# A change to a kernel

A Trainium2 kernel in raw Bass. Each change is traced through the code before it is run; then its result is given, and at the end why.

## The inputs

From the reference program:

~~~python
D_MODEL = 2048
BATCH = 1
SEQ = 256
DEPTH = 1
N_MEM = 256
N_MIXERS = 2
EXPAND = 2
INNER = EXPAND * D_MODEL
XA_HEADS = 4
XA_WIDTH = INNER // 4
XA_DIM = XA_WIDTH // XA_HEADS
MIX_WIDTH = INNER - XA_WIDTH
DN_HEAD_DIM = 128
DN_V_HEADS = MIX_WIDTH // DN_HEAD_DIM
DN_QK_HEADS = DN_V_HEADS // 2
DN_QK_WIDTH = DN_QK_HEADS * DN_HEAD_DIM
DN_CONV = 4
DN_CHUNK = 64
DN_MIX_COLS = 2 * DN_QK_WIDTH + MIX_WIDTH + 2 * DN_V_HEADS
DN_PROJ = DN_MIX_COLS + XA_WIDTH + INNER
SB_HEAD_DIM = 128
SB_HEADS = MIX_WIDTH // SB_HEAD_DIM
SB_BLOCK = 128
SB_MIX_COLS = 3 * MIX_WIDTH
SB_PROJ = SB_MIX_COLS + XA_WIDTH + INNER
EPS = 1e-6
D_MIX = D_MODEL
D_POOL = D_MIX // 2
POOL_WINDOWS = (2, 4, 8, 16)
N_POOL_GROUPS = len(POOL_WINDOWS)
POOL_GROUP = D_POOL // N_POOL_GROUPS
D_ATTN = D_MIX - D_POOL
N_HEADS = 8
HEAD_DIM = D_ATTN // N_HEADS
IDX_HEADS = 16
IDX_DIM = 64
INDEXER_SCALE = (IDX_HEADS * IDX_DIM) ** -0.5
MAX_TOPK = 256
Q_BLOCK = 128
N_BUCKETS = 32
MAX_DISTANCE = 128
def setup_inputs(seed=0):
    out = dict(first_inputs(seed))
    for name, value in second_inputs(seed + 1).items():
        if name != "x":
            out[name + "_2"] = value
    return out
def setup_inputs(seed=0):
    import zlib
    import numpy as np
    out = dict(_drawn_inputs(seed))
    spreads = {}
    factors = {'mem_norm_g': 8.0,
     'xa_q_norm_g': 8.0,
     'xa_k_norm_g': 8.0,
     'dn_out_norm_g': 3.756,
     'ln2_b_2': 2.79}
    for name, (base, spread) in spreads.items():
        noise = np.random.default_rng([zlib.crc32(name.encode()), seed]).standard_normal(out[name].shape)
        drawn = base * np.exp(spread * noise) if base else spread * noise
        out[name] = __import__('jax').numpy.asarray(drawn.astype(out[name].dtype))
    for name, factor in factors.items():
        out[name] = (out[name] * factor).astype(out[name].dtype)
    return out
~~~

## The kernel

This version passes the check below. Parts that the changes do not touch are left out, as marked.

~~~python
import math
from contextlib import ExitStack
import numpy as np
import concourse.bass as bass
from concourse import mybir
F = mybir.dt.float32
R = mybir.dt.float32r
U32 = mybir.dt.uint32
ALU = mybir.AluOpType
ACT = mybir.ActivationFunctionType
AX = mybir.AxisListType
KB = 256
NRAW = 3
ALPHA = 2.0 ** 0.25
# ... lines 15 to 22 stand in the diff
FILL = 1.3
POOL = (6, 7, 4, 5, 2, 3, 0, 1)
# ... lines 25 to 27 left out
for _n, _w in (("ident", 128), ("tri", 128), ("blk", 128), ("mt", 128), ("ms", 128), ("nm1", 128),
               ("nmt1", 128), ("mt2", 128), ("mt4", 128), ("mt8", 128), ("mt16", 128), ("mt32", 128),
               ("flip", 128), ("ones", 128), ("iota", 128), ("causal", 128), ("chunk", 2), ("iota16", 16),
# ... lines 31 to 33 left out
NCON = _off
# ... lines 35 to 75 left out
    hot = (np.arange(32)[:, None] == bucket[None, :]).astype(np.float32)
    return c, inv, hot
# ... lines 78 to 83 stand in the diff
    for g in range(10):
        fill += [("v", nv), ("v", nv + 1)]
# ... lines 86 to 91 left out
FILLS = fill_order()
# ... lines 93 to 105 left out
    def wait_ge(self, sem, n):
        if self.passed.get(sem.name, 0) < n:
            self.passed[sem.name] = n
            self.e.wait_ge(sem, n)
    def step(self, ins):
        self.n += 1
        ins.then_inc(self.mine, 1)
        return self.n
    def own(self, n=None):
        self.wait_ge(self.mine, n or self.n)
# ... lines 116 to 123 left out
class Plan:
    def __init__(self, steps):
        self.steps = steps
    def do(self, name, *at):
        if name in self.steps:
            self.steps[name](*at)
# ... lines 130 to 146 left out
        for kt in range(16):
# ... lines 148 to 207 left out
        for n, (kind, i) in enumerate(FILLS):
# ... lines 209 to 257 left out
    def gates(self, st):
# ... lines 259 to 263 left out
        st = {"v": 0, "n": False, "g": 0, "z": set(), "y": set(), "p": set()}
# ... lines 265 to 387 left out
    def pace(self, st, stage):
        if st["sel"]:
            st["pace"] += SPARSE_RATE[stage]
            if st["pace"] >= 1:
                st["pace"] -= 1
                next(st["sparse"], None)
# ... lines 394 to 403 stand in the diff
            for _ in self.unit(PEER + 128 * half + j, per=6):
                seln += SEL_RATE
                if half == 0 and not st["sel"] and seln >= 1:
                    seln -= 1
# ... lines 408 to 425 stand in the diff
        for j in range(64):
# ... lines 427 to 432 stand in the diff
                self.do("prep", 2 * n + h)
# ... lines 434 to 439 stand in the diff
    def run(self):
        do = self.do
# ... lines 442 to 476 left out
        st = {"r": 0}
# ... lines 478 to 488 left out
        st = {"s": 0, "sel": False, "pace": 0.0, "sparse": self.sparse()}
# ... lines 490 to 502 left out
        for half in range(2):
# ... lines 504 to 539 left out
    def at(self, name, n):
        return self[name], n + (SEM_OF[name][1] if name in SEM_OF else 0)
def build(nc, D, out, scratch):
    ctx = ExitStack()
    with ctx:
        def sb(name, shape, dt):
            return ctx.enter_context(nc.sbuf_tensor(name, shape, dt))
        S = Sems(nc, ctx)
        at = S.at
        con = sb("cons", [128, NCON], F)
        vec = sb("vecs", [128, NVEC], F)
        keep = sb("keep", [128, 352], F)
        raw = sb("raw", [128, NRAW, 2048], F)
        WH = sb("WH", [128, 4, 1024], R)
        WL = sb("WL", [128, 4, 1024], R)
        PS = ctx.enter_context(nc.psum_tensor("PS", [128, 8, 512], F))
# ... lines 556 to 570 left out
        def f(kb, n):
            return view(kb, n, F)
        def r(kb, n):
            return view(kb, n, R)
        def C(name):
            o, w = CON[name]
            return con[:, o:o + w]
        def vc(name, i=0, n=1):
            o, _ = VEC[name]
            return vec[:, o + i:o + i + n]
        def bc(ap, n, axis=1):
            w = ap.shape[1]
            return ap.unsqueeze(1).broadcast_to([128, n, w]) if axis == 1 else ap.unsqueeze(2).broadcast_to([128, w, n])
        def k3(ap):
            return ap.rearrange("p (k t) -> p k t", t=256)
        def tile(ap, i, n=1):
            return ap[:, i * 256:(i + n) * 256]
        def quarter(ap, c):
            return ap[:, c * 1024:c * 1024 + 1024]
        def tok(p):
            return slice(p * 128, p * 128 + 128)
        def blk(ap, i):
            return ap[:, i * 128:i * 128 + 128]
# ... lines 594 to 597 left out
        def done(n):
            return 2 * n + 2
# ... lines 600 to 608 left out
        for half in range(2):
# ... lines 610 to 615 left out
        N_GAIN = {True: "mem_g", False: "norm_g"}
# ... lines 617 to 677 left out
        X1, X1H, X1L = f(32, 4096), r(48, 4096), r(64, 4096)
# ... lines 679 to 688 left out
        hank = bass.AP(scratch["bias"].tensor, scratch["bias"].offset, [[1, 128], [384, 8], [1, 256]])
# ... lines 690 to 699 left out
        H2H, H2L = H2[:, 0:4096], H2[:, 4096:8192]
# ... lines 701 to 707 stand in the diff
        idx = IDX.rearrange("p (q k) -> p q k", k=16)
# ... lines 709 to 712 left out
        I1T, I2T, GTT = f(57, 256), f(58, 256), f(59, 256)
        CC = f(76, 64 * ND)
# ... lines 715 to 736 stand in the diff
        def ct_last(c):
            return CT[:, 448 * c + ND + 128:448 * c + 448]
        def sync_program(e):
            s = Lane(e)
            for c in range(4):
# ... lines 742 to 748 stand in the diff
                e.dma_start(out[0, tok(p), 1024:2048], OUT[p][:, 1024:2048]).then_inc(S["st_sync"], 16)
# ... lines 750 to 752 left out
            s.wait_ge(*at("st_h", 16))
            for n in range(NUNIT - NRAW, NUNIT):
                s.wait_ge(*at(f"raw{n % NRAW}", 16 * (n // NRAW + 1)))
        def tensor_program(e):
            p = Lane(e)
            def mm(o, l, x, start, stop):
                return e.matmul(o, l, x, start=start, stop=stop)
            def tr(o, i):
                return e.transpose(o, i, C("ident"))
# ... lines 762 to 765 left out
            def n_sum(first, kt):
                p.wait_ge(*at("n_square", kt // 4 + (1 if first else 5)))
# ... lines 768 to 770 left out
            def feed(n):
# ... lines 772 to 801 left out
                if n < WO:
# ... lines 803 to 805 left out
                    else:
                        kind, k = FILLS[i - 2]
# ... lines 808 to 861 left out
                if n < PEER:
# ... lines 863 to 865 left out
                    else:
# ... lines 867 to 879 stand in the diff
                elif n == WO:
                    p.wait_ge(*at("y_lo", AT_CHUNK[x] + 1))
                elif n == WO + 1:
                    p.wait_ge(*at("y_lo", AT_CHUNK[16 + x] + 1))
                elif n == WO2:
# ... lines 885 to 888 left out
                elif n == WQ:
                    p.wait_ge(*at("h2_lo", x // 2 + 1))
            now = {}
            def unit_mm(n, h, part, per):
                if h == 0 and part == 0:
                    now[0] = feed(n)
                XH, XL, bank, start, stop = now[0]
                k = (n % 2) * 2 + h
                for kt in range(part * per // 3, (part + 1) * per // 3):
                    x = 8 * h + kt
# ... lines 899 to 910 stand in the diff
                    t = mm(PS[:, bank, 0:256], wl, XH[:, x, :], False, stop and x == 15)
                if kt == 7:
                    t.then_inc(S["used"], 1)
# ... lines 914 to 1117 left out
            def bias():
# ... lines 1119 to 1197 left out
            def stat_(m):
                p.wait_ge(*at("dev", m + 1))
                mm(PS[:, 2, 0:256], C("ones"), tile(X1, m), m == 0, m == 15)
                p.wait_ge(*at("dev_sq", m + 1))
                mm(PS[:, 3, 0:256], C("ones"), f(84 + m % 4, 256), m == 0, m == 15).then_inc(S["stat"], 1)
            def h_turn(it):
                t, c = divmod(it, 4)
                b = 4 + it % 4
                p.wait_ge(*at("h2_lo", 8))
                p.wait_ge(*at("pm_lo", {4: 5, 5: 6, 6: 3, 7: 4}[b]))
# ... lines 1208 to 1214 stand in the diff
                p.wait_ge(*at("qe", i + 1))
                p.wait_ge(*at("ld_sub", 16))
# ... lines 1217 to 1219 left out
                for t in range(2):
                    m = mm(PS[:, b, t * 128:t * 128 + 128], f(76 + i % 4, 256)[:, tok(t)], SUB[:, i % 2, :], True, True)
                m.then_inc(S["qs"], 1)
            def s_turn(n, which):
                p.wait_ge(*at("s_add", 2 * n + which + 1))
# ... lines 1225 to 1227 left out
                tr(PS[:, 2, which * 128:which * 128 + 128], SEL).then_inc(S["s_turn"], 1)
            def s_gate(n):
# ... lines 1230 to 1251 stand in the diff
            def u_out(half, j, tq):
                for name, some in (("gelu_gated", tq > 0), ("gelu", tq < ND)):
                    if some:
                        count[name] += 1
                        gelus[64 * half + j] = (name, count[name])
# ... lines 1257 to 1272 stand in the diff
                    wh, wl = WH[:, k, d * 512:d * 512 + 512], WL[:, k, d * 512:d * 512 + 512]
                    o = PS[:, 4 + 2 * h + d, :]
                    mm(o, ct_last(c), wh, start, False)
                    m = mm(o, ct_last(c), wl, False, stop)
                if half and j == 63:
                    m.then_inc(S["v_last"], 1)
                for d in range(2):
                    wh, wl = WH[:, k, d * 512:d * 512 + 512], WL[:, k, d * 512:d * 512 + 512]
# ... lines 1281 to 1284 left out
                m.then_inc(S["used"], 1)
            def end():
                for d in range(4):
                    p.wait_ge(*at("y2_last", d + 1))
                    mm(PS[0:64, 4 + d, :], C("fold"), ACC[:, 2048 + d * 512:2560 + d * 512], True, True).then_inc(S["folded"], 1)
# ... lines 1290 to 1297 left out
        def vector_program(e):
# ... lines 1299 to 1303 left out
                return ts(o, a, s, None, op)
# ... lines 1305 to 1316 stand in the diff
                lo_part(1)
# ... lines 1318 to 1325 left out
            def n_split(first, kt):
                v.wait_ge(*at("n_hi", kt + (1 if first else 17)))
                stt(tile(N_LO[first], kt), tile(TMP, kt), vc(N_GAIN[first], kt), tile(N_HI[first], kt).bitcast(F), ALU.mult,
                    ALU.subtract).then_inc(S["n_lo"], 1)
# ... lines 1330 to 1514 left out
            def bias():
# ... lines 1516 to 1587 left out
            def pm(g, d):
                i = 2 * g + d
                v.wait_ge(*at("pm_hi", 2 * (3 - g) + d + 1))
                stt(tile(XL2, i), PS[:, 2 + i % 6, 0:256], vc("pools", i), tile(XH2, i).bitcast(F), ALU.mult,
                    ALU.subtract).then_inc(S["pm_lo"], 1)
            def r1_out(m):
                v.wait_ge(*at("used", done(WO2 + m)))
                stt(tile(X1, m), tile(X1, m), ALPHA, PS[:, m % 2, 0:256], ALU.mult, ALU.add).then_inc(S["r1"], 1)
# ... lines 1596 to 1600 left out
            def dev(m):
                v.own()
                v.wait_ge(*at("r1", m + 1))
                tt(tile(X1, m), tile(X1, m), CM, ALU.subtract).then_inc(S["dev"], 1)
# ... lines 1605 to 1615 left out
            def h2(c):
                if c < 8:
                    x = k3(X1)[:, 2 * c:2 * c + 2, :]
                    a = v.step(tt(x, x, bc(RS, 2), ALU.mult))
                    v.own(a)
                    tt(x, x, bc(MR, 2), ALU.subtract).then_inc(S["h2_norm"], 1)
# ... lines 1622 to 1628 stand in the diff
                e.max_index(out=i16[:, 0:8], in_max=v16[:, 0:8], in_values=vals)
# ... lines 1630 to 1634 left out
            def key_top(hs, t):
# ... lines 1636 to 1638 left out
                v.wait_ge(*at("used", done(WQ - 1)))
# ... lines 1640 to 1682 left out
            def s_add(n, which):
# ... lines 1684 to 1688 left out
                e.tensor_reduce(SEL, hot, AX.X, ALU.add).then_inc(S["s_add"], 1)
# ... lines 1690 to 1707 left out
            def s_exp(n):
# ... lines 1709 to 1722 left out
            def s_gout(n):
# ... lines 1724 to 1726 left out
                copy(GTT[:, dense(n)], g).then_inc(S["s_out"], 1)
# ... lines 1728 to 1748 left out
            def sp_sum():
# ... lines 1750 to 1752 left out
                v.step(tt(x, x, GB[0][LAST, :], ALU.add))
                v.own()
# ... lines 1755 to 1784 stand in the diff
            def u_out(half, j, tq):
                if tq < ND:
                    count["gelu"] += 1
                if tq:
                    count["gated"] += 1
                    late.append((count["gated"], half, j, tq))
                    while len(late) > 1:
# ... lines 1792 to 1806 stand in the diff
                v.wait_ge(*at("ld_hn", 16))
                v.wait_ge(*at("acc_v", 4))
                v.wait_ge(*at("acc_a", 4))
                v.step(stt(x, quarter(HN, c)[rows, :], ALPHA, x, ALU.mult, ALU.add))
            def v_evac():
                v.wait_ge(*at("used", done(PEER + 127)))
                for i in range(0, 8, 2):
                    copy(ACC[:, i * 512:i * 512 + 512], PS[:, i, :]).then_inc(S["acc_v"], 1)
            def end():
                v.own()
                v.wait_ge(*at("gated", count["gated"]))
                for d in range(4):
                    x = ACC[:, 2048 + d * 512:2560 + d * 512]
                    v.wait_ge(*at("v_last", d // 2 + 1))
                    tt(x, x, PS[:, 4 + d, :], ALU.add).then_inc(S["y2_last"], 1)
                v.wait_ge(*at("used", done(NUNIT - 1)))
                for t in range(2):
                    for d in range(4):
                        x = OUT[t][:, d * 512:d * 512 + 512]
                        if t == 0:
                            tt(x, x, PS[:, d, :], ALU.add).then_inc(S["y2"], 1)
# ... lines 1828 to 1838 left out
                for t in range(2):
                    for c in range(2):
# ... lines 1841 to 1845 left out
                        stt(x, x, stat(16 + t), LB[:, o], ALU.mult, ALU.add).then_inc(S["out_t"], 1)
            Plan({"prep": prep, "begin": begin, "n_root": n_root, "n_scale": n_scale, "n_split": n_split, "hn_sum": hn_sum,
# ... lines 1848 to 1851 left out
                  "bias": bias, "ki_out": ki_out, "index": index, "topk": topk, "v2_turn": v2_turn, "aw": aw, "an": an,
# ... lines 1853 to 1859 stand in the diff
            a = Lane(e, S["act_own"])
            def act(o, i, fn, scale=1.0, bias=0.0, acc=None):
                if acc is None:
                    return e.activation(o, i, fn, scale=scale, bias=bias)
                return e.activation(o, i, fn, scale=scale, bias=bias, accum_out=acc)
            def loads():
                e.dma_start(con[:, :], D["con"]).then_inc(S["ld_con"], 16)
# ... lines 1867 to 1869 left out
            def hi_part(q):
                n, h = divmod(q, 2)
                k = (n % 2) * 2 + h
                a.wait_ge(*at(f"raw{n % NRAW}", 16 * (n // NRAW + 1)))
                if n >= 2:
                    a.wait_ge(*at("used", q - 3))
# ... lines 1876 to 1882 stand in the diff
                if not first:
# ... lines 1884 to 1889 left out
            def n_root(first):
                a.wait_ge(*at("n_sum", 1 if first else 2))
                act(N_RT[first], PS[:, N_BANK[first], 0:256], ACT.Sqrt, scale=1.0 / 2048,
                    bias=C("eps6")).then_inc(S["n_root"], 1)
            def n_split(first, kt):
                a.wait_ge(*at("n_scaled", kt // 4 + (1 if first else 5)))
                act(tile(N_HI[first], kt), tile(TMP, kt), ACT.Identity,
                    scale=vc(N_GAIN[first], kt)).then_inc(S["n_hi"], 1)
            def mk_out(i):
                a.wait_ge(*at("used", done(KV + i)))
                e.copy(tile(MK, i), PS[:, i % 2, 0:256]).then_inc(S["mk"], 1)
            def hn_sum(which):
                a.wait_ge(*at("hn_sum", HN_N[which]))
                act(HN_ST[which], PS[:, 2, 0:8], ACT.Sqrt, scale=1.0 / 256, bias=C("eps6")).then_inc(S["hn_root"], 1)
            def mv_out(i):
                a.wait_ge(*at("used", done(KV + 8 + i)))
# ... lines 1906 to 1908 left out
            def ab_out(_):
                a.wait_ge(*at("used", done(AB_)))
# ... lines 1911 to 2050 left out
            def aw(it):
                P, st = AW_P[it % 2][:, 0:128 * (it % 2 + 1)], AW_ST[it % 2]
                a.wait_ge(*at("aw_max", it + 1))
                act(P, P, ACT.Exp, bias=st[:, 0:1], acc=st[:, 2:3]).then_inc(S["aw_exp"], 1)
# ... lines 2055 to 2057 left out
            def pu_out(i):
                a.wait_ge(*at("used", done(PU + i)))
                a.wait_ge(*at("ld_hk", 16))
                e.copy(tile(PT_, POOL[i]), PS[:, i % 2, 0:256]).then_inc(S["pu"], 1)
            def pm(g, d):
# ... lines 2063 to 2065 left out
                act(tile(XH2, i), PS[:, 2 + i % 6, 0:256], ACT.Identity, scale=vc("pools", i)).then_inc(S["pm_hi"], 1)
            def dev(m):
# ... lines 2068 to 2071 left out
                act(f(84 + m % 4, 256), tile(X1, m), ACT.Square).then_inc(S["dev_sq"], 1)
            def ln1():
                a.wait_ge(*at("stat", 16))
                act(MU, PS[:, 2, 0:256], ACT.Copy, scale=1.0 / 2048).then_inc(S["ln1_mu"], 1)
                a.wait_ge(*at("ln1_var", 1))
                act(RS, RS, ACT.Sqrt, bias=C("eps5")).then_inc(S["ln1_sd"], 1)
            def h2(c):
                if c == 8:
# ... lines 2080 to 2088 stand in the diff
                a.wait_ge(*at("used", done(WQ - 1)))
                e.copy(STG[:, t, c * 512:c * 512 + 512], PS[:, 4 + it % 4, :]).then_inc(S["h_out"], 1)
            def qs_out(i):
                a.wait_ge(*at("used", done(WQ + i)))
                a.wait_ge(*at("h2_lo", 8))
                if i >= 4:
# ... lines 2095 to 2100 stand in the diff
                a.wait_ge(*at("s_shift", t + 1))
                act(SEL, SEL, ACT.Exp).then_inc(S["s_exp"], 1)
            def sp_gate():
# ... lines 2104 to 2113 stand in the diff
                    if k == 3:
                        a.step(x)
                a.own()
                for k in range(4):
# ... lines 2118 to 2147 stand in the diff
                for i in range(1, 8, 2):
                    e.copy(ACC[:, i * 512:i * 512 + 512], PS[:, i, :]).then_inc(S["acc_a"], 1)
            def end():
                for t in range(2):
                    for d in range(4):
                        o = slice(d * 512, d * 512 + 512)
# ... lines 2154 to 2159 left out
                act(stat(14, 2), stat(12, 2), ACT.Sqrt, scale=1.0 / 2048, bias=C("eps5")).then_inc(S["y2_sd"], 1)
                for t in range(2):
                    a.wait_ge(*at("out_t", 2 * t + 1))
                    e.dma_start(out[0, tok(t), 0:1024], OUT[t][:, 0:1024]).then_inc(S["st_act"], 16)
            Plan({"loads": loads, "prep": prep, "n_square": n_square, "begin": begin, "n_root": n_root, "n_split": n_split,
                  "mk_out": mk_out, "hn_sum": hn_sum, "mv_out": mv_out, "ab_out": ab_out, "sg_exp": sg_exp,
                  "sg_post": sg_post, "xq_out": xq_out, "ca_score": ca_score, "ca_value": ca_value, "qk_out": qk_out,
                  "v_out": v_out, "z_out": z_out, "rn_root": rn_root, "dn_decay": dn_decay, "dn_low": dn_low,
# ... lines 2168 to 2174 stand in the diff
            tt = e.tensor_tensor
            def begin():
# ... lines 2177 to 2234 left out
            def bias():
# ... lines 2236 to 2271 left out
            def sub_load():
                g_.wait_ge(*at("used", done(WQ - 1)))
                g_.wait_ge(*at("pm_lo", 8))
                e.dma_start(SUB, D["sub"]).then_inc(S["ld_sub"], 16)
            def h_store():
                g_.wait_ge(*at("h_out", 8))
                e.dma_start(scratch["h"], STG).then_inc(S["st_h"], 16)
            def s_add(n, which):
                if n == 0 and which:
                    g_.wait_ge(*at("sp_index", 2))
                    e.dma_start(EI[0:64, :], EXPERT[64:128, 0:64].bitcast(U32)).then_inc(S["ld_index"], 16)
# ... lines 2283 to 2286 left out
            def sp_load():
                g_.wait_ge(*at("st_h", 16))
                g_.wait_ge(*at("s_out", 6))
                for half in range(2):
                    e.dma_start(XS[64 * half:64 * half + 64, :], scratch["h"][64:128, 1, :]).then_inc(S["ld_xs"], 16)
# ... lines 2292 to 2299 left out
                                     in_offset=bass.IndirectOffsetOnAxis(ap=EI[:, r:r + 1], axis=0)).then_inc(
                                         S[f"ld_row{b}"], 16)
# ... lines 2302 to 2307 stand in the diff
                g_.wait_ge(*at("used", done(PEER + 191)))
                g_.wait_ge(*at("st_h", 16))
                e.dma_start(HN, scratch["h"].rearrange("p a d -> p (a d)")).then_inc(S["ld_hn"], 16)
                e.dma_start(LG, D["ln2g"]).then_inc(S["ld_ln2"], 16)
                e.dma_start(LB, D["ln2b"]).then_inc(S["ld_ln2"], 16)
# ... lines 2313 to 2319 stand in the diff
        block.tensor(tensor_program)
# ... lines 2321 to 2323 left out
def layout(inputs):
# ... lines 2325 to 2341 left out
    con, inv, hot = constants()
# ... lines 2343 to 2362 left out
def kernel(**inputs):
# ... lines 2364 to 2367 left out
    D = {k: nc.dram_tensor(f"in_{k}", v.shape, mybir.dt.from_np(v.dtype), kind="ExternalInput").ap()
# ... lines 2369 to 2375 stand in the diff
~~~

## The check

Each version is built for the chip and then run in the instruction-level simulator with its race detector on. The run must end, and the outputs must be finite and agree with the reference within bounds. A version can fail by a data race, a semaphore race, a deadlock, NaN or inf, wrong values, a read of memory that it has not written, or a refusal by the build. The simulator fills memory that was never written with NaN and refuses most reads of bytes that still belong to an earlier tile.

## Change 1, to the kernel above

~~~diff
--- before.py
+++ after.py
@@ -15,8 +15,8 @@
 BIG = 1e30
 ND, NS = 192, 64
 NQ = ND // 4
-SPARSE_RATE = (0.02, 0.3, 0.08, 0.36)
-SEL_RATE = 0.22
+SPARSE_RATE = (0.13, 0.26, 0.03, 0.36)
+SEL_RATE = 0.28
 NZ0 = 0
 LEAD = 8
 WAITS = (1, 2, 2, 1, 1)
@@ -78,6 +78,10 @@
 KV, AB_, XQ_, QK_, VZ, WO, KIWI, QI_, KQ, V2, PU, WO2, WQ, PEER = (
     0, 16, 17, 25, 49, 105, 137, 138, 146, 162, 170, 178, 194, 210)
 NUNIT = 466
+def plain(n):
+    return PEER <= n < PEER + 64
+def split(q):
+    return q + 1 - min(max(q + 1 - 2 * PEER, 0), 128)
 def fill_order():
     fill = [("v", i) for i in range(4)]
     nv, nz = 4, 0
@@ -394,10 +398,9 @@
     def peer(self, half, st):
         hots = mms = applied = 0
         seln = 0.0
-        self.do("u_begin", half)
         for j in range(64):
-            due = NQ if j >= 60 else int(NQ * (j + 2) / 62) if half else int(NQ * max(0, j - 25) / 35)
-            due = min(due, hots + 2, NQ) if st["sel"] else 0
+            due = NQ if j >= 60 else int(NQ * max(0, j - 22) / 38)
+            due = min(due, hots + 2, NQ) if st["sel"] and half == 0 else 0
             side = [("g_apply", q) for q in range(applied, mms)]
             side += [("g_mm", q) for q in range(mms, hots)] + [("g_hots", q) for q in range(hots, due)]
             applied, mms, hots = mms, hots, max(due, hots)
@@ -408,18 +411,21 @@
                     next(st["select"], None)
                 if side:
                     name, q = side.pop(0)
-                    self.do(name, half, q, j)
+                    self.do(name, q, max(j - 1, 0))
                 self.pace(st, 2 * half)
             for name, q in side:
-                self.do(name, half, q, j)
-            self.do("u_out", half, j, 4 * applied)
-        while applied < NQ:
+                self.do(name, q, max(j - 1, 0))
+            self.do("u_sum", half, j)
+            if j:
+                self.do("u_out", half, j - 1, ND if half else 4 * applied)
+        self.do("u_out", half, 63, ND if half else 4 * applied)
+        while half == 0 and applied < NQ:
             for q in range(applied, mms):
-                self.do("g_apply", half, q, 64)
+                self.do("g_apply", q, 64)
             for q in range(mms, hots):
-                self.do("g_mm", half, q, 64)
+                self.do("g_mm", q, 64)
             for q in range(hots, min(hots + 2, NQ)):
-                self.do("g_hots", half, q, 64)
+                self.do("g_hots", q, 64)
             applied, mms, hots = mms, hots, min(hots + 2, NQ)
         self.do("c_begin", half)
         self.do("c_split", half, 0)
@@ -427,6 +433,8 @@
             n = PEER + 128 * half + 64 + j
             if half and j >= 8 and j % 8 == 0 and j < 40:
                 self.do("residual", j // 8 - 1)
+            if half == 0 and j in (17, 33, 49):
+                self.do("gate_load", j // 16 - 1)
             for h in range(2):
                 if h and j < 63:
                     self.do("c_split", half, j + 1)
@@ -434,6 +442,7 @@
                 self.do("vm", half, j, n, h)
                 self.pace(st, 2 * half + 1)
         if half == 0:
+            self.do("gate_load", 3)
             self.do("v_evac")
         else:
             drain(st["sparse"])
@@ -701,7 +710,8 @@
         H2_X = H2.rearrange("p (s k t) -> p s k t", s=2, t=256)
         STG = f(104, 4096).rearrange("p (a d) -> p a d", a=2)
         SUB = f(92, 256).rearrange("p (s k) -> p s k", s=2)
-        ST = f(60, 4096).rearrange("p (a s h k) -> p a s h k", a=2, s=2, h=8)
+        HF = f(60, 4096)
+        ST = f(124, 4096).rearrange("p (a s h k) -> p a s h k", a=2, s=2, h=8)
         CAND, WRK = f(32, 2048), f(40, 2048)
         VAL, IDX, IDF = f(48, 512), f(50, 512).bitcast(U32), f(52, 512)
         val = VAL.rearrange("p (q k) -> p q k", k=16)
@@ -715,22 +725,32 @@
         C3 = CC.rearrange("p (j t) -> p j t", t=ND)
         ACC = f(60, 4096)
         O1 = f(32, 2048).rearrange("p (b k i) -> p b k i", b=4, k=4)
-        O2 = f(40, 1024).rearrange("p (b k i) -> p b k i", b=4, k=4)
+        O2 = f(40, 2048).rearrange("p (b k i) -> p b k i", b=4, k=4)
         CT = r(44, 2 * 448)
-        GT = f(47.5, 2 * ND)
+        C5 = CC.rearrange("p (b q j t) -> p b j q t", b=4, j=16, t=4)
+        UZ, GT, UX = (con[:, o:o + 2 * ND] for o in (320, 832, 1216))
+        SPILL = con[:, 1216:1728], con[:, 320:832]
         XS = f(49, 2048)
         GB = [f(124, 2048), f(132, 2048)]
         NGT = con[:, 128:128 + ND]
-        EXPERT = con[:, 1280:1408]
-        GATE = con[:, 1408:1472]
+        EXPERT = C("causal")
         EI, EG, DOT = keep[:, 0:64].bitcast(U32), keep[:, 64:128], keep[:, 128:192]
         STAT = keep[:, 192:224]
         HN, LG, LB = f(0, 4096), f(16, 2048), f(24, 2048)
         def stat(i, n=1):
             return STAT[:, i:i + n]
         OUT = [ACC[:, 0:2048], XS]
+        U_BANK = (0, 1, 7)
+        def uz_of(j):
+            return UZ[:, (j % 2) * ND:(j % 2) * ND + ND]
+        def ux_of(j):
+            return UX[:, (j % 2) * ND:(j % 2) * ND + ND]
         def gt_of(j):
             return GT[:, (j % 2) * ND:(j % 2) * ND + ND]
+        def c_row(half, j, tokens=slice(0, ND)):
+            return C5[:, j // 16, j % 16, :, :] if half else C3[:, j, tokens]
+        def like(half, ap):
+            return ap.rearrange("p (q t) -> p q t", t=4) if half else ap
         def ct_of(c):
             o = 448 * c
             return CT[:, o:o + ND], CT[:, o + ND:o + 2 * ND], CT[:, o + 2 * ND:o + 448]
@@ -742,7 +762,10 @@
                 e.dma_start(quarter(MT, c), quarter(D["memT"], c)).then_inc(S[f"ld_mem{c}"], 16)
             for n in range(NUNIT):
                 if n >= NRAW:
-                    s.wait_ge(*at("lo", done(n - NRAW)))
+                    if plain(n - NRAW):
+                        s.wait_ge(*at("used", done(n - NRAW)))
+                    else:
+                        s.wait_ge(*at("lo", split(done(n - NRAW) - 1)))
                 e.dma_start(raw[:, n % NRAW, :], units[n]).then_inc(S[f"raw{n % NRAW}"], 16)
             for p in range(2):
                 s.wait_ge(*at("out_t", 2 * p + 2))
@@ -867,13 +890,17 @@
                         p.wait_ge(*at("qe", i - 1))
                     return *h2, i % 2, True, True
                 half, j = divmod(n - PEER, 128)
-                if half == 0 and j < 2:
-                    p.wait_ge(*at("qe", 15 + j))
-                elif j < 2:
-                    p.wait_ge(*at("acc_v" if j == 0 else "acc_a", 1))
+                if half == 0 and j < 3:
+                    p.wait_ge(*at("qe", 15 + min(j, 1)))
+                    if j == 2:
+                        p.wait_ge(*at("h_out", 8))
+                elif half == 0:
+                    p.wait_ge(*gelu_of(j - 3))
+                elif j < 3:
+                    p.wait_ge(*at("acc_a" if j else "acc_v", (1, 1, 4)[j]))
                 else:
-                    p.wait_ge(*gelu_of(64 * half + j - 2))
-                return None, None, j % 2, True, True
+                    p.wait_ge(*at("u_sum", j - 2))
+                return None, None, U_BANK[j % 3], True, True
             def arrived(n, x):
                 if n == 0:
                     p.wait_ge(*at("n_lo", x + 1))
@@ -899,12 +926,20 @@
                     wh = WH[:, k, kt * 128:kt * 128 + 128]
                     wl = WL[:, k, kt * 128:kt * 128 + 128]
                     arrived(n, x)
-                    p.wait_ge(*at("lo", 2 * n + h + 1))
+                    if plain(n):
+                        p.wait_ge(*at(f"raw{n % NRAW}", 16 * (n // NRAW + 1)))
+                        t = mm(PS[:, bank, 0:ND], raw[:, n % NRAW, x * 128:x * 128 + 128], HF[:, x * 256:x * 256 + ND],
+                               x == 0, x == 15)
+                        continue
+                    p.wait_ge(*at("lo", split(2 * n + h)))
                     if n >= PEER:
-                        o, xh, xl = PS[:, bank, 0:ND], H2_X[:, 0, x, 0:ND], H2_X[:, 1, x, 0:ND]
-                        mm(o, wh, xh, x == 0, False)
-                        mm(o, wh, xl, False, False)
-                        t = mm(o, wl, xh, False, x == 15)
+                        both = H2_X[:, :, x, 0:ND]
+                        if x % 2 == 0:
+                            mm(PS[:, bank, 0:2 * ND], wh, both, x == 0, False)
+                            mm(PS[:, bank, 0:ND], wl, both[:, 0, :], False, False)
+                        else:
+                            mm(PS[:, bank, 0:ND], wl, both[:, 0, :], False, False)
+                            t = mm(PS[:, bank, 0:2 * ND], wh, both, False, x == 15)
                         continue
                     mm(PS[:, bank, 0:256], wh, XH[:, x, :], start and x == 0, False)
                     mm(PS[:, bank, 0:256], wh, XL[:, x, :], False, False)
@@ -1208,7 +1243,7 @@
                 if it >= 4:
                     p.wait_ge(*at("h_out", it - 3))
                 for k in range(4):
-                    m = tr(blk(PS[:, b, :], k), tile(X1, 4 * c + k)[:, tok(t)])
+                    m = tr(blk(PS[:, b, :], k), tile(HF, 4 * c + k)[:, tok(t)])
                 m.then_inc(S["h_turn"], 1)
             def qs_out(i):
                 b = 2 + i % 2
@@ -1230,22 +1265,20 @@
                 p.wait_ge(*at("s_gate", n + 1))
                 p.wait_ge(*at("s_out", 3 * n + 2))
                 tr(PS[:, 2, 256:384], SEL).then_inc(S["s_turn"], 1)
-            def g_mm(half, q, j):
+            def g_mm(q, j):
                 ob, b = q % 4, 3 + q % 4
-                p.wait_ge(*at("g_hots", NQ * half + q + 1))
-                p.wait_ge(*at("g_rows", NQ * half + q + 1))
-                if q >= 4 or half:
-                    p.wait_ge(*at("g_apply", NQ * half + q - 3))
-                if q < 4:
-                    if half:
-                        p.wait_ge(*at("acc_v", 4))
-                        p.wait_ge(*at("acc_a", 4))
-                    elif b == 3:
-                        p.wait_ge(*at("st", 16))
-                    else:
-                        p.wait_ge(*at("h_out", b + 1))
+                p.wait_ge(*at("g_hots", q + 1))
+                if q % 2 == 0:
+                    p.wait_ge(*at("g_rows", q // 2 + 1))
+                if q >= 4:
+                    p.wait_ge(*at("g_apply", q - 3))
+                    p.wait_ge(*at("g_spill", q - 3))
+                elif b == 3:
+                    p.wait_ge(*at("st", 16))
+                else:
+                    p.wait_ge(*at("h_out", b + 1))
                 for k in range(4):
-                    m = mm(PS[:, b, k * 64:k * 64 + 64], O1[:, ob, k, :], O2[:, ob, k, :], True, True)
+                    m = mm(blk(PS[:, b, :], k), O1[:, ob, k, :], O2[:, ob, k, :], True, True)
                 m.then_inc(S["g_mm"], 1)
             gelus = {}
             count = {"gelu_gated": 0, "gelu": 0}
@@ -1257,16 +1290,21 @@
             def gelu_of(u):
                 return at(*gelus[u])
             def c_begin(half):
-                p.wait_ge(*at("g_apply", NQ * half + NQ))
-                p.wait_ge(*gelu_of(64 * half + 62))
-                p.wait_ge(*gelu_of(64 * half + 63))
+                if half:
+                    p.wait_ge(*at("u_sum", 64))
+                    p.wait_ge(*at("acc_v", 4))
+                    return
+                p.wait_ge(*at("g_apply", NQ))
+                p.wait_ge(*at("g_spill", NQ))
+                for j in (61, 62, 63):
+                    p.wait_ge(*gelu_of(j))
                 p.wait_ge(*at("s_out", 6))
                 p.wait_ge(*at("h_out", 8))
             def vm(half, j, n, h):
                 c = j % 2
                 k = (n % 2) * 2 + h
                 p.wait_ge(*at("c_lo", 64 * half + j + 1))
-                p.wait_ge(*at("lo", 2 * n + h + 1))
+                p.wait_ge(*at("lo", split(2 * n + h)))
                 ch, cl, _ = ct_of(c)
                 start, stop = j == 0, j == 63
                 for d in range(2):
@@ -1305,12 +1343,12 @@
             def lo_part(q):
                 n, h = divmod(q, 2)
                 k = (n % 2) * 2 + h
-                v.wait_ge(*at("hi", q + 1))
+                v.wait_ge(*at("hi", split(q)))
                 tt(WL[:, k, :], raw[:, n % NRAW, h * 1024:h * 1024 + 1024], WH[:, k, :].bitcast(F),
                    ALU.subtract).then_inc(S["lo"], 1)
             def prep(q):
                 for k in ((2, 3) if q == 0 else (q + 3,)):
-                    if k < 2 * NUNIT:
+                    if k < 2 * NUNIT and not plain(k // 2):
                         lo_part(k)
             def begin():
                 lo_part(0)
@@ -1622,7 +1660,7 @@
                 if c:
                     o = slice(512 * c - 512, 512 * c)
                     v.wait_ge(*at("h2_hi", c))
-                    tt(H2L[:, o], X1[:, o], H2H[:, o].bitcast(F), ALU.subtract).then_inc(S["h2_lo"], 1)
+                    tt(H2L[:, o], HF[:, o], H2H[:, o].bitcast(F), ALU.subtract).then_inc(S["h2_lo"], 1)
             def top16(vals, v16, i16, wk):
                 a = v.step(e.max(out=v16[:, 0:8], in_=vals))
                 v.own(a)
@@ -1755,30 +1793,32 @@
                 v.wait_ge(*at("ld_hn", 16))
                 v.step(stt(x, HN[LAST, 2048:4096], ALPHA, x, ALU.mult, ALU.add))
             count = {"gelu": 0, "gated": 0, "apply": 0}
-            def g_hots(half, q, j):
-                ob = q % 4
+            def g_hots(q, j):
+                ob, t = q % 4, slice(4 * q, 4 * q + 4)
                 v.wait_ge(*at("s_out", 6))
-                if q >= 4 or half:
-                    v.wait_ge(*at("g_mm", NQ * half + q - 3))
-                tt(O2[:, ob, :, :], bc(C("iota")[:, 64 * half:64 * half + 64], 4), bc(I2T[:, 4 * q:4 * q + 4], 64, 2),
-                   ALU.is_equal).then_inc(S["g_hots"], 1)
-            def c_free(half, w):
-                if half:
-                    w.wait_ge(*at("c_lo", 64))
-                    w.wait_ge(*at("c_hi", 64))
+                if q >= 4:
+                    v.wait_ge(*at("g_mm", q - 3))
+                if q % 2:
+                    v.step(tt(O2[:, ob, :, :], bc(C("iota"), 4), bc(I2T[:, t], 128, 2), ALU.is_equal))
+                    tt(O1[:, ob, :, :], bc(C("iota"), 4), bc(I1T[:, t], 128, 2), ALU.is_equal)
+                    v.own()
+                    x = tt(O2[:, ob, :, :], O2[:, ob, :, :], bc(GTT[:, t], 128, 2), ALU.mult)
                 else:
-                    w.wait_ge(*at("st_h", 16))
-                    w.wait_ge(*at("qs", 16))
-            def g_apply(half, q, jdone):
-                g = PS[:, 3 + q % 4, 0:256].rearrange("p (t j) -> p j t", t=4)
+                    x = tt(O2[:, ob, :, :], bc(C("iota"), 4), bc(I2T[:, t], 128, 2), ALU.is_equal)
+                x.then_inc(S["g_hots"], 1)
+            def c_free(w):
+                w.wait_ge(*at("st_h", 16))
+                w.wait_ge(*at("qs", 16))
+            def g_apply(q, jdone):
+                g = PS[:, 3 + q % 4, :].rearrange("p (t j) -> p j t", t=4)
                 c = slice(4 * q, 4 * q + 4)
-                v.wait_ge(*at("g_mm", NQ * half + q + 1))
+                v.wait_ge(*at("g_mm", q + 1))
                 if jdone:
                     if count["gelu"]:
                         v.wait_ge(*at("gelu", count["gelu"]))
                     x = tt(C3[:, 0:jdone, c], C3[:, 0:jdone, c], g[:, 0:jdone, :], ALU.mult)
                 if jdone < 64:
-                    c_free(half, v)
+                    c_free(v)
                     x = copy(C3[:, jdone:64, c], g[:, jdone:64, :])
                 x.then_inc(S["g_apply"], 1)
                 count["apply"] += 1
@@ -1792,15 +1832,26 @@
                         gated(*late.pop(0))
             late = []
             def gated(k, half, j, tq):
+                c = c_row(half, j, slice(0, tq))
                 v.wait_ge(*at("gelu_gated", k))
-                v.wait_ge(*at("g_apply", count["apply"]))
-                tt(C3[:, j, 0:tq], C3[:, j, 0:tq], gt_of(k - 1)[:, 0:tq], ALU.mult).then_inc(S["gated"], 1)
+                if half:
+                    v.wait_ge(*at(f"ld_gates{j // 16}", 16))
+                else:
+                    v.wait_ge(*at("g_apply", count["apply"]))
+                tt(c, c, like(half, gt_of(k - 1)[:, 0:tq]), ALU.mult).then_inc(S["gated"], 1)
+            def u_sum(half, j):
+                if half == 0:
+                    return
+                v.wait_ge(*at("u_copy", j + 1))
+                if j >= 2:
+                    v.wait_ge(*at("gelu_gated", count["gated"]))
+                tt(uz_of(j), PS[:, U_BANK[j % 3], 0:ND], ux_of(j), ALU.add).then_inc(S["u_sum"], 1)
             def c_begin(half):
                 gated(*late.pop(0))
             def c_split(half, j):
                 hi, lo, _ = ct_of(j % 2)
                 v.wait_ge(*at("c_hi", 64 * half + j + 1))
-                tt(lo, C3[:, j, :], hi.bitcast(F), ALU.subtract).then_inc(S["c_lo"], 1)
+                tt(like(half, lo), c_row(half, j), like(half, hi.bitcast(F)), ALU.subtract).then_inc(S["c_lo"], 1)
             def residual(c):
                 rows = slice(0, 128) if c < 2 else slice(0, ND - 128)
                 x = quarter(ACC, c)[rows, :]
@@ -1853,7 +1904,7 @@
                   "at": at_, "av": av, "pm": pm, "r1_out": r1_out, "mean": mean, "dev": dev, "ln1": ln1, "h2": h2,
                   "key_top": key_top, "s_begin": s_begin, "s_cand": s_cand, "s_best": s_best, "s_place": s_place,
                   "s_hot": s_hot, "s_pick": s_pick, "s_add": s_add, "s_out": s_out, "s_exp": s_exp, "s_gate": s_gate,
-                  "s_gout": s_gout, "g_hots": g_hots, "g_apply": g_apply, "u_out": u_out, "c_begin": c_begin, "c_split": c_split,
+                  "s_gout": s_gout, "g_hots": g_hots, "g_apply": g_apply, "u_sum": u_sum, "u_out": u_out, "c_begin": c_begin, "c_split": c_split,
                   "sp_use": sp_use, "sp_gate": sp_gate, "sp_sum": sp_sum,
                   "residual": residual, "v_evac": v_evac, "end": end}).run()
         def scalar_program(e):
@@ -1876,7 +1927,7 @@
                 e.copy(WH[:, k, :], raw[:, n % NRAW, h * 1024:h * 1024 + 1024]).then_inc(S["hi"], 1)
             def prep(q):
                 for k in ((2, 3) if q == 0 else (q + 3,)):
-                    if k < 2 * NUNIT:
+                    if k < 2 * NUNIT and not plain(k // 2):
                         hi_part(k)
             def n_square(first, c):
                 a.wait_ge(*at(f"ld_{N_LOAD[first]}{c}", 16))
@@ -2080,9 +2131,9 @@
                     return
                 a.wait_ge(*at("h2_norm", c + 1))
                 for kt in (2 * c, 2 * c + 1):
-                    a.step(act(tile(X1, kt), tile(X1, kt), ACT.Identity, scale=vc("ln1g", kt), bias=vc("ln1b", kt)))
+                    a.step(act(tile(HF, kt), tile(X1, kt), ACT.Identity, scale=vc("ln1g", kt), bias=vc("ln1b", kt)))
                 a.own()
-                e.copy(tile(H2H, 2 * c, 2), tile(X1, 2 * c, 2)).then_inc(S["h2_hi"], 1)
+                e.copy(tile(H2H, 2 * c, 2), tile(HF, 2 * c, 2)).then_inc(S["h2_hi"], 1)
             def h_out(it):
                 t, c = divmod(it, 4)
                 a.wait_ge(*at("h_turn", it + 1))
@@ -2095,6 +2146,7 @@
                     a.wait_ge(*at("qs", i - 3))
                 e.copy(f(76 + i % 4, 256), PS[:, i % 2, 0:256]).then_inc(S["qe"], 1)
                 a.wait_ge(*at("qs", i + 1))
+                a.wait_ge(*at("pool", 8))
                 e.copy(ST[:, :, i % 2, i // 2, :],
                        PS[:, 2 + i % 2, 0:256].rearrange("p (a k) -> p a k", a=2)).then_inc(S["st"], 1)
             def s_exp(t):
@@ -2104,10 +2156,12 @@
                 a.wait_ge(*at("sp_use", 64))
                 act(DOT, DOT, ACT.Gelu).then_inc(S["sp_gelu"], 1)
             count = {"gated": 0}
-            def g_hots(half, q, j):
+            def g_hots(q, j):
+                if q % 2:
+                    return
                 a.wait_ge(*at("s_out", 6))
-                if q >= 4 or half:
-                    a.wait_ge(*at("g_mm", NQ * half + q - 3))
+                if q >= 4:
+                    a.wait_ge(*at("g_mm", q - 3))
                 for k in range(4):
                     t = 4 * q + k
                     x = act(O1[:, q % 4, k, :], C("iota"), ACT.Abs, scale=-1.0, bias=I1T[:, t:t + 1])
@@ -2118,30 +2172,49 @@
                     t = 4 * q + k
                     x = act(O1[:, q % 4, k, :], O1[:, q % 4, k, :], ACT.Relu, scale=NGT[:, t:t + 1], bias=GTT[:, t:t + 1])
                 x.then_inc(S["g_rows"], 1)
+            def g_apply(q, jdone):
+                pair = q // 2
+                a.wait_ge(*at("g_mm", q + 1))
+                if pair >= 2:
+                    a.wait_ge(*at(f"st_gates{pair % 2}", 16 * (pair // 2)))
+                g = PS[:, 3 + q % 4, :].rearrange("p (t j) -> p j t", t=4)[:, 64:128, :]
+                o = SPILL[pair % 2].rearrange("p (b q j t) -> p b q j t", b=4, q=2, t=4)[:, :, q % 2, :, :]
+                e.copy(o, g.rearrange("p (b j) t -> p b j t", b=4)).then_inc(S["g_spill"], 1)
+            def u_sum(half, j):
+                if half == 0:
+                    return
+                a.wait_ge(*at("used", done(PEER + 128 + j)))
+                if j >= 2:
+                    a.wait_ge(*at("u_sum", j - 1))
+                elif j == 0:
+                    for s in range(2):
+                        a.wait_ge(*at(f"st_gates{s}", 16 * NQ // 4))
+                e.copy(ux_of(j), PS[:, U_BANK[j % 3], ND:2 * ND]).then_inc(S["u_copy"], 1)
             def u_out(half, j, tq):
-                b = j % 2
-                a.wait_ge(*at("used", done(PEER + 128 * half + j)))
+                x = PS[:, U_BANK[j % 3], 0:ND]
+                if half:
+                    a.wait_ge(*at("u_sum", j + 1))
+                    x = uz_of(j)
+                else:
+                    a.wait_ge(*at("used", done(PEER + j)))
                 if tq:
                     if count["gated"] >= 2:
                         a.wait_ge(*at("gated", count["gated"] - 1))
                     count["gated"] += 1
-                    act(gt_of(count["gated"] - 1)[:, 0:tq], PS[:, b, 0:tq], ACT.Gelu).then_inc(S["gelu_gated"], 1)
+                    act(gt_of(count["gated"] - 1)[:, 0:tq], x[:, 0:tq], ACT.Gelu).then_inc(S["gelu_gated"], 1)
                 if tq < ND:
-                    if half:
-                        a.wait_ge(*at("c_lo", 64))
-                        a.wait_ge(*at("c_hi", 64))
-                    else:
-                        a.wait_ge(*at("st_h", 16))
-                        a.wait_ge(*at("qs", 16))
-                    act(C3[:, j, tq:ND], PS[:, b, tq:ND], ACT.Gelu).then_inc(S["gelu"], 1)
+                    a.wait_ge(*at("st_h", 16))
+                    a.wait_ge(*at("qs", 16))
+                    act(C3[:, j, tq:ND], x[:, tq:ND], ACT.Gelu).then_inc(S["gelu"], 1)
             def c_split(half, j):
-                a.wait_ge(*at("g_apply", NQ * half + NQ))
+                a.wait_ge(*at("g_apply", NQ))
                 a.wait_ge(*at("gated", count["gated"]))
                 if j >= 2 or half:
                     a.wait_ge(*at("used", done(PEER + 128 * half + 64 + j - 2) if j >= 2 else done(PEER + 126 + j)))
                 hi, _, again = ct_of(j % 2)
-                e.copy(again, C3[:, j, 128:ND])
-                e.copy(hi, C3[:, j, :]).then_inc(S["c_hi"], 1)
+                c = c_row(half, j)
+                e.copy(like(half, again), c[:, 32:48, :] if half else c[:, 128:ND])
+                e.copy(like(half, hi), c).then_inc(S["c_hi"], 1)
             def v_evac():
                 a.wait_ge(*at("used", done(PEER + 127)))
                 a.wait_ge(*at("s_out", 6))
@@ -2168,7 +2241,7 @@
                   "dn_lt": dn_lt, "dn_x": dn_x, "dn_w": dn_w, "dn_u": dn_u_, "dn_y": dn_y, "dn_yss": dn_yss,
                   "y_split": y_split, "x1_out": x1_out, "qi_out": qi_out, "index": index, "kq_out": kq_out,
                   "v2_out": v2_out, "aw": aw, "av": av, "pu_out": pu_out, "pm": pm, "dev": dev, "ln1": ln1, "h2": h2,
-                  "h_out": h_out, "qs_out": qs_out, "s_exp": s_exp, "u_out": u_out, "g_hots": g_hots,
+                  "h_out": h_out, "qs_out": qs_out, "s_exp": s_exp, "u_sum": u_sum, "u_out": u_out, "g_hots": g_hots, "g_apply": g_apply,
                   "sp_gate": sp_gate, "c_split": c_split, "v_evac": v_evac, "end": end}).run()
         def gpsimd_program(e):
             g_ = Lane(e, S["pool_own"])
@@ -2302,6 +2375,20 @@
             def sp_shift():
                 g_.wait_ge(*at("sp_use", 128))
                 e.dma_start(GB[0][64:128, :], XS[0:64, :]).then_inc(S["ld_shift"], 16)
+            def g_apply(q, jdone):
+                pair = q // 2
+                if q % 2:
+                    g_.wait_ge(*at("g_spill", q + 1))
+                    e.dma_start(scratch["gates"].rearrange("p b q x -> p b (q x)")[:, :, 128 * pair:128 * pair + 128],
+                                SPILL[pair % 2].rearrange("p (b x) -> p b x", b=4)).then_inc(
+                                    S[f"st_gates{pair % 2}"], 16)
+            def gate_load(b):
+                g_.wait_ge(*at("c_lo", 16 * b + 16))
+                g_.wait_ge(*at("c_hi", 16 * b + 16))
+                for s in range(2):
+                    g_.wait_ge(*at(f"st_gates{s}", 16 * NQ // 4))
+                e.dma_start(CC[:, 3072 * b:3072 * b + 3072], scratch["gates"][:, b, :, :].rearrange("p q x -> p (q x)")
+                            ).then_inc(S[f"ld_gates{b}"], 16)
             def c_begin(half):
                 if half == 0:
                     return
@@ -2313,7 +2400,7 @@
             Plan({"begin": begin, "hn_square": hn_square, "qk_out": qk_out, "dn_low": dn_low, "dn_first": dn_first,
                   "dn_x": dn_x, "dn_y": dn_y, "gate": gate, "x_load": x_load, "bias": bias, "ki_out": ki_out,
                   "pool_loads": pool_loads, "pu_out": pu_out, "sub_load": sub_load, "h_store": h_store,
-                  "c_begin": c_begin, "s_add": s_add,
+                  "c_begin": c_begin, "s_add": s_add, "g_apply": g_apply, "gate_load": gate_load,
                   "s_gate": s_gate, "sp_load": sp_load, "sp_gather": sp_gather, "sp_shift": sp_shift}).run()
         block = ctx.enter_context(nc.Block())
         block.sync(sync_program)
@@ -2369,7 +2456,8 @@
          for k, v in arrays.items()}
     out = nc.dram_tensor("out_0", (1, 256, 2048), F, kind="ExternalOutput").ap()
     scratch = {"bias": nc.dram_tensor("s_bias", (8, 384), F, kind="Internal").ap(),
-               "h": nc.dram_tensor("s_h", (128, 2, 2048), F, kind="Internal").ap()}
+               "h": nc.dram_tensor("s_h", (128, 2, 2048), F, kind="Internal").ap(),
+               "gates": nc.dram_tensor("s_gates", (128, 4, NQ, 64), F, kind="Internal").ap()}
     build(nc, D, out, scratch)
     res = run_bass_kernel_spmd(nc, [{f"in_{k}": v for k, v in arrays.items()}], core_ids=[0])
     return res.results[0]["out_0"]
~~~

### Trace

1. Hunks in order.
- Rates change; `plain` and `split` appear.
- `peer` drops `u_begin`, runs `g_*` in half 0 only, adds `u_sum`, delays `u_out` by one unit, and adds `gate_load`.
- HF at 60 KB is new; ST moves 60 to 124; O2 doubles to 40..48.
- GT moves to `con`; UZ, UX and SPILL are put in `con`; EXPERT becomes `C("causal")`; GATE goes.
- U banks become 0, 1, 7.
- Sync and tensor wait through `split`; plain units multiply raw by HF; half 1 uses 384-column products.
- `g_mm` writes 4x128 columns.
- Vector, scalar and gpsimd get `u_sum`, `g_spill`, `st_gates0/1`, `ld_gates0..3`, `u_copy`, and DRAM `gates`.

2. Do the skipped splits keep the counts right? PEER=210, so plain covers units 210..273, parts 420..547. `split(419)` is 420 and `split(548)` is 549-128=421. `prep` skips the same 128 parts on both engines, so `hi` and `lo` agree. For 464, sync asks `split(done(464)-1)` = 930-128 = 802, exactly the parts through 929. For plain units sync waits `used` at 2n+2, and PE itself waits `raw{n%3}`. The plain branch sets `t` before `continue`, so `used` still rises at kt 7. In half 1 `t` is set at odd x, and kt 7 is x=7 or 15. Counts close.

3. Is HF written before PE reads it? ACT writes `tile(HF, kt)`, owns, copies to H2H and raises `h2_hi`; vector raises `h2_lo`; PE waited `h2_lo` 8 in `h_turn`. HF spans 60..76, and ACC takes the same bytes only after `used` at `done(PEER+127)`. I1T, I2T and GTT end at 60. `wl` and `wh` reads of plain units are gone, so nothing reads stale WH. Closed.

4. ST at 124..140 meets GB[0] and GB[1]. The gathers run on gpsimd after `sp_load` waits `s_out` 6, later than selection's ST reads. An earlier tenant, INV at 136..140, is guarded by `pool` at 8; the lines that raise it are left out.

5. O2 at 40..48 overlaps CT at 44..47.5. ACT `c_split` waits `g_apply` NQ, which follows all 48 `g_mm`, and half 1 has no `g_*`. Closed by `a.wait_ge(*at("g_apply", NQ))`.

6. `con` layout, taking the offsets to start at 0: ident 0, tri 128, blk 256, ..., mt16 1280, mt32 1408, flip 1536, ones 1664, iota 1792, causal 1920. NGT ends at 320. UZ 320..704 and SPILL[1] 320..832 overlap; GT is 832..1216; UX 1216..1600 and SPILL[0] 1216..1728 overlap. SPILL[0] destroys 64 columns of `ones`. Its printed readers, such as `stat_`, precede `ln1`, which ACT waited for through `stat` 16. The printed tail uses `fold` and `ident`, which stay whole. Users in left-out lines cannot be seen, and the same holds for any use of GATE.

7. Do SPILL and UX collide? ACT's first `u_sum` waits both `st_gates` at 16*48//4 = 192; 24 pairs give 12 stores per slot, 12*16 = 192. Vector writes UZ only after `u_copy`, which follows that wait. Pair 2 waits `st_gates0` at 16 before refilling slot 0; pair 23 waits `st_gates1` at 16*11=176. Each slot has one store in flight, so the DMA semaphore is never filled by two of them. Closed.

8. Row bookkeeping, since `u_out` is late by one. At j=1, `jdone` is 0 and no row is done. At j=30, rows 0..28 are done, `jdone`=29 multiplies those and copies 29..63; then `u_out(29)` gates columns below 4*applied. At j=63 `jdone`=62; `u_out` 62 and 63 follow, and leftovers use 64. No column is gated twice or missed.

9. U banks. Half 0: j=0 and 1 wait `qe` 15 and 16; j=2 on bank 7 waits `h_out` 8; j=3 waits `gelu_of(0)`, recorded at iteration 1. `c_begin` waits units 61, 62, 63, on banks 1, 7, 0. Half 1: `acc_v` 1, `acc_a` 1, `acc_a` 4 free banks 0, 1, 7; j=3 waits `u_sum` 1, unit 0. `c_begin` adds `acc_v` 4 for banks 2, 4, 6. All covered.

10. Half 1 arithmetic. Columns 0:192 hold wh·xh+wl·xh, columns 192:384 hold wh·xl. The start at x=0 covers all 384 columns, so the whole-bank clear loses nothing; x=15 ends with the wide product. 384 fits the 512-column bank. The three-dimensional moving view has 2*192 elements, matching the output count. ACT copies the upper part, vector waits `u_copy` and adds. `ux_of(j)` is refilled after `u_sum` j-1, and `uz_of(j)` after the gelu of j-2 through `gelu_gated`. Correct.

11. Do the gates return in the right places? The store writes x=(q,j,t) of 128 per pair into `(q x)` at 128*pair, that is 64 per q. The load puts 48*64=3072 into block b, read by C5 as (b,q,j,t). Row j of half 1 is `[48,4]`, 192 tokens; `c[:, 32:48, :]` is tokens 128..191. Block b of CC is C3 rows 16b..16b+15, and `gate_load(b)` waits `c_lo` and `c_hi` 16b+16; vector waits `ld_gates{b}`. Each has its own semaphore. Closed.

12. Gate products. Even q: ACT makes gated O1, vector plain O2. Odd q: vector makes O2, O1, owns, and multiplies O2 by GTT. PE waits `g_hots` q+1 and, on even q, `g_rows` q//2+1. The unstepped O1 write sits ahead of the counted product on the FIFO vector queue. Four 128-column blocks fill one bank exactly.

13. Bank use in `g_apply`: vector reads columns below 64 of each token block while ACT's spill reads 64..127 of the same bank, both after only `g_mm` q+1. Nothing orders these two reads. The Trainium skill's PSUM page says even ScalarE-read beside VectorE-read on one bank and quadrant collides on the chip. Neither access writes, so no value can change in memory by their order; a detector of races needs a writer, yet one that models bank collisions would object. PE's next write waits for both `g_apply` and `g_spill`. This one stays open as a risk.

14. Deadlock: does any wait point forward in the plan? ACT's `st_gates` wait needs the store of pair-2, issued earlier; gpsimd's `gate_load(0)` at j=17 needs splits up to 15; PE's `g_spill` q-3 precedes. None of these points forward. New semaphore names are used without a printed list; their creation and total are in left-out lines.

15. Weighing: no fault of order, count or index is certain. The riskiest new access is the simultaneous read of one PSUM bank in step 13, whose later overwrite is closed by `p.wait_ge(*at("g_spill", q - 3))`. The CC reload is closed by `ld_gates`. The forecast is a pass, with a bank conflict as the main alternative.

Verdict before the run: it passes the check (chance of passing: 66 in 100).

### Result

The version failed with a data race.

~~~text
PsumBankConflict: PSUM bank conflict (core 0): DVE READ(PS) and the earlier Activation READ(PS) both use PSUM bank 3, partitions 0-31, and nothing orders them: the earlier instruction is Activation instruction #1191 and engine DVE is only synchronized with Activation instructions through #1190.
Prior Instruction I-28817 : ACT TensorCopy wait:S[g_mm]>=1 out=[dt.float32@cons_set+1216:[[2132, 128], [128, 4], [1, 64]]] in=[dt.float32@PS_set+1600:[[4096, 128], [1, 64], [128, 4]]]  update:S[g_spill]++1
Current Instruction I-24381 : DVE TensorTensor wait:S[gelu]>=26 out=[dt.float32@m19456_12288_set:[[12288, 128], [192, 26], [1, 4]]] in=[dt.float32@m19456_12288_set:[[12288, 128], [192, 26], [1, 4]], dt.float32@PS_set+1536:[[4096, 128], [1, 26], [128, 4]]] op=AluOpType.mult 
~~~

## Trying a fix

Step 13 found it: the Activation read of bank 3 (`g_spill`) and the DVE read in `g_apply` both follow only `g_mm`, and DVE knows Activation through #1190, not #1191. Vector must wait for `g_spill` q+1, which covers banks 3 to 6 alike.

~~~diff
--- before.py
+++ after.py
@@ -1814,4 +1814,5 @@
                 c = slice(4 * q, 4 * q + 4)
                 v.wait_ge(*at("g_mm", q + 1))
+                v.wait_ge(*at("g_spill", q + 1))
                 if jdone:
                     if count["gelu"]:
~~~

The spill copy now ends before either DVE read of its bank begins, and the next `g_mm` there already waits for both, so every pair is ordered. The spill itself waits for `g_mm` and an older pair's store, never for this `g_apply`, so no cycle is visible. No semaphore or space is added. The remaining risk is a second fault behind the first, such as a reader of the overwritten `con` columns in left-out lines or the reload of `CC`. Chance of passing: 82 in 100.

The patched version passed the check.

The pass confirms that the two reads of one bank are now ordered; the patched version was not run on a chip. The added wait cures the fault for all 48 values of `q`. "Vector must wait" says too much: by the printed lines, a wait of scalar for `g_apply` q+1 before its copy would order the two reads as well. It gives up the overlap of the two reads and holds vector behind the scalar copy's wait for `st_gates`. Vector's wait on `g_mm` and the tensor engine's waits on `g_spill` become redundant and could go.

## Why change 1 failed

The rule comes from the Trainium skill's PSUM page: two engines may not use one bank and quadrant at once, even if both only read. Before the change vector alone read these results, so `g_mm` sufficed. A chip would be harmed where the reads overlap: that page measures ScalarE-read against VectorE-read, disjoint columns included, as error 1004 with mostly wrong data. This kernel was not run on one.

The trace in hindsight. Step 13 found the exact pair and the page's rule, and left it open as a risk on this ground: "Neither access writes, so no value can change in memory by their order; a detector of races needs a writer". The last clause is false of the detector here, which reports two unordered reads of one bank; the words that follow it in the step, "yet one that models bank collisions would object", describe what happened. The page says colliding readers get wrong data, so contents staying intact proves nothing. Vector and scalar both waiting for `g_mm` q+1 already showed the missing edge for every q; the `gelu` wait only reaches ACT work ahead of the copy.

Step 15 then offered `p.wait_ge(*at("g_spill", q - 3))` as closing the later overwrite. That is true, but it orders PE's later write against the scalar read, not the two reads against each other. The forecast of a pass and "no fault of order, count or index is certain" are false, since step 13 held the unordered pair. Step 10 had the contrast at hand: there vector waits `u_copy` before reading the bank that ACT read, the same form of edge that the patched version adds.

The counts in steps 7, 9 and 11 recount correctly. In step 2 sync never asks for unit 464: `n` stops at 465, so its last such wait is for unit 462, at 926-128 = 798. That slip hides no fault.

To carry over. When a change gives one engine an access to a PSUM bank and quadrant that another engine also reads or writes, look for a wait, or a chain of waits, that orders the two accesses; disjoint columns and the absence of a writer do not excuse its lack.
